# A change to a kernel

A Trainium2 kernel in Tile for eight cores. Each change is traced through the code before it is run; then its result is given, and at the end why.

## The inputs

From the reference program:

~~~python
D_MODEL = 2048
BATCH = 1
SEQ = 256
DEPTH = 1
CHUNK = 64
M_WIDTH = D_MODEL // 2
R_WIDTH = D_MODEL - M_WIDTH
M_HEADS = 4
M_HEAD_DIM = M_WIDTH // M_HEADS
R_BLOCKS = 8
R_BLOCK_DIM = R_WIDTH // R_BLOCKS
CONV_WIDTH = 4
LRU_C = 8.0
N_GROUPS = 4
EXPERTS_PER_GROUP = 8
N_EXPERTS = N_GROUPS * EXPERTS_PER_GROUP
TOP_K = 2
D_EXPERT = D_MODEL // 4
MOE_BLOCK = 128
EPS = 1e-6
IN_SPLITS = [M_WIDTH, M_WIDTH, M_WIDTH, M_WIDTH, M_HEADS, M_HEADS, R_WIDTH, R_WIDTH]
IN_WIDTH = sum(IN_SPLITS)
kernel_name = 'hybrid_mlstm_rglru_hmoe_block'
_first_inputs = setup_float32
_narrow_inputs = setup_float32
~~~

The reference program's inputs, by name, type and shape, before any split over the cores:

~~~text
x: bfloat16 [1, 256, 2048]
c: bfloat16 [1, 2048]
w_ada: bfloat16 [1, 2048, 12288]
b_ada: bfloat16 [1, 12288]
w_in: bfloat16 [1, 2048, 6152]
b_gates: bfloat16 [1, 8]
conv_qk: bfloat16 [1, 4, 2048]
mh_norm_g: bfloat16 [1, 1024]
lru_conv_w: bfloat16 [1, 4, 1024]
lru_conv_b: bfloat16 [1, 1024]
w_lru_a: bfloat16 [1, 8, 128, 128]
b_lru_a: bfloat16 [1, 1024]
w_lru_x: bfloat16 [1, 8, 128, 128]
b_lru_x: bfloat16 [1, 1024]
lru_lambda: bfloat16 [1, 1024]
lru_norm_g: bfloat16 [1, 1024]
w_out: bfloat16 [1, 2048, 2048]
w_group: bfloat16 [1, 2048, 4]
b_group: bfloat16 [1, 4]
w_router: bfloat16 [1, 2048, 32]
b_router: bfloat16 [1, 32]
w_e_gate: bfloat16 [1, 32, 2048, 512]
w_e_up: bfloat16 [1, 32, 2048, 512]
w_e_down: bfloat16 [1, 32, 512, 2048]
final_g: bfloat16 [2048]
~~~

## The kernel

This version passes the check below. Parts that the changes do not touch are left out, as marked.

~~~python
import numpy as np
from contextlib import ExitStack
from concourse import bass, mybir
BF = mybir.dt.bfloat16
F32 = mybir.dt.float32
I32 = mybir.dt.int32
OP = mybir.AluOpType
AF = mybir.ActivationFunctionType
AX = mybir.AxisListType
A4 = ("core_a", "core_b")
A8 = ("core_a", "core_b", "hbm")
ALL = [list(range(8))]
EPS = 1e-6
LN64 = 4.1588830833596715
def input_shard_spec():
    return {
        "mh_norm_g": (None, A4),
        "lru_conv_w": (None, None, A4),
        "lru_conv_b": (None, A4),
        "b_lru_a": (None, A4),
        "b_lru_x": (None, A4),
        "lru_lambda": (None, A4),
# ... lines 23 to 30 left out
def kernel(tc, ins, outs):
    nc = tc.nc
    V, S, G, T, Y = nc.vector, nc.scalar, nc.gpsimd, nc.tensor, nc.sync
# ... lines 34 to 39 left out
    h4 = pid // 2
    par = pid % 2
    with tc.sbuf_pool(name="cst", bufs=1) as cst, tc.sbuf_pool(name="wring", bufs=11) as wring, \
            tc.sbuf_pool(name="big", bufs=3) as big, tc.sbuf_pool(name="sm", bufs=2) as sm, \
            tc.psum_pool(name="pa", bufs=4) as pa, tc.psum_pool(name="pb", bufs=4) as pb:
        def bank(pool=pb):
            return pool.tile([128, 512], F32, name="bank")
        def wtile():
            return wring.tile([128, 4096], BF, name="w")
        def bigt(dt=BF):
            return big.tile([128, 4096], BF, name="bigt")
        ag1 = cst.tile([128, 8, 4], F32, name="ag1")
        agh = cst.tile([128, 8, 38], F32, name="agh")
        yall = cst.tile([128, 8, 2, 256], BF, name="yall")
        x1all = cst.tile([128, 8, 2, 256], BF, name="x1all")
        lgall = cst.tile([128, 8, 2, 37], F32, name="lgall")
        rs = yall
        fin = x1all
        fss = cst.tile([128, 8, 2], F32, name="fss")
        stream = []
        def dep(inst, other, sync=False):
            tc.add_manual_dep(inst.ins, other.ins.name, mybir.DependencyInfo(mybir.DependencyClass.Sync if sync else mybir.DependencyClass.NoSync, mybir.DependencyReason.DATA), reason="order")
        def bulk1(out, in_, **kw):
            d = Y.dma_start(out=out, in_=in_, **kw)
            if len(stream) >= 4:
                dep(d, stream[-4], True)
            stream.append(d)
        def bulk(out, in_, split, **kw):
            for q in range(4):
                if split == 1 and out.shape[1] == 2:
                    o, i = out[:, q // 2, (q % 2) * 1024:(q % 2 + 1) * 1024], in_[:, q // 2, (q % 2) * 1024:(q % 2 + 1) * 1024]
                else:
                    w = out.shape[1] // 4
                    o, i = out[:, q * w:(q + 1) * w], in_[:, q * w:(q + 1) * w]
                bulk1(o, i, **kw)
        def table(name, after):
            p = S.preload_act_table_set(name)
            if after is not None:
                dep(p, after)
            return p
        cT = cst.tile([128, 16], BF, name="cT")
        Y.dma_start(out=cT[:], in_=ins["c"][0].rearrange("(p a) -> p a", a=16))
        prow = cst.tile([14, 256], BF, name="prow")
        cq = ins["conv_qk"][0].rearrange("j (g c) -> j g c", g=2)
        Y.dma_start(out=prow[0:4, :], in_=cq[:, 0, bass.ds(h4 * 256, 256)])
        x_sb = big.tile([128, 2, 2048], BF, name="bigt")
# ... lines 86 to 88 left out
        idf = cst.tile([128, 128], F32, name="idf")
        G.memset(idf[:], 0.0)
        G.affine_select(out=idf[:], in_=idf[:], compare_op=OP.not_equal, fill=1.0, base=0, pattern=[[-1, 128]], channel_multiplier=1)
        brow = cst.tile([6, 256], BF, name="brow")
# ... lines 93 to 98 left out
        wada = {}
        def load_ada(s):
            t = wtile()
            v = t[:].rearrange("p (a c) -> p a c", c=256)
            bulk(v, wav[:, :, s, bass.ds(pid, 1), :].rearrange("p a r c -> p a (r c)"), 8)
            wada[s] = v
        load_ada(1)
        load_ada(0)
        wr = cst.tile([128, 2, 36], BF, name="wr")
        bg = cst.tile([1, 8], BF, name="bg")
        brt = cst.tile([1, 36], BF, name="brt")
        fgb = cst.tile([128, 256], BF, name="fgb")
        wlr = cst.tile([128, 2, 2, 128], BF, name="wlr")
        oh = cst.tile([128, 16], F32, name="oh")
        xsh = cst.tile([128, 2, 256], BF, name="xsh")
        wiv = ins["w_in"][0].rearrange("(a p) c -> p a c", p=128)
        c0 = par * 4104
        def load_in(c, cond=None):
            t = wtile()
            v = t[:].rearrange("p (a c) -> p a c", c=256)
            kw = {} if cond is None else dict(cond=cond)
            bulk(v, wiv[:, :, bass.ds(c, 256)], 8, **kw)
            return v
        evn = par < 1
        wA = load_in(h4 * 256 + c0)
        wB = load_in(h4 * 256 + c0 + 1024)
        wg = cst.tile([128, 16, 8], BF, name="wg")
# ... lines 126 to 130 left out
        wD = load_in(h4 * 256 + 3072, evn)
        wC = load_in(h4 * 256 + 2048, evn)
# ... lines 133 to 158 left out
        idb = cst.tile([128, 128], BF, name="idb")
        V.tensor_copy(idb[:], idf[:])
        onef = cst.tile([128, 128], F32, name="onef")
        V.memset(onef[:], 1.0)
        oneb = cst.tile([128, 256], BF, name="oneb")
        V.memset(oneb[:], 1.0)
        e6 = cst.tile([6, 6, 2], BF, name="e6")
        V.memset(e6[:], 0.0)
        V.tensor_copy(e6[:, :, 0], idf[0:6, 0:6])
        upf = cst.tile([128, 128], F32, name="upf")
        G.affine_select(out=upf[:], in_=onef[:], compare_op=OP.is_ge, fill=0.0, base=0, pattern=[[1, 128]], channel_multiplier=-1)
        sub = cst.tile([128, 128], BF, name="sub")
        G.affine_select(out=sub[:], in_=oneb[:, 0:128], compare_op=OP.is_gt, fill=0.0, base=0, pattern=[[1, 128]], channel_multiplier=-1)
        neg = cst.tile([128, 128], F32, name="neg")
        V.tensor_scalar(neg[:], upf[:], -1e30, 1e30, OP.mult, OP.add)
        iot = cst.tile([128, 256], BF, name="iot")
        G.iota(iot[:], pattern=[[1, 256]], base=1, channel_multiplier=0, allow_small_or_imprecise_dtypes=True)
        epst = cst.tile([128, 3], F32, name="epst")
# ... lines 177 to 179 left out
        eps = epst[:, 0:1]
        def rsq(out, ssum, scale, tb=None):
            i = S.activation(out, ssum, AF.Ln, bias=eps, scale=scale)
            if tb is not None:
                dep(i, tb)
            return S.activation(out, out, AF.Exp, scale=-0.5)
        with tc.collective(replica_groups=ALL, sems=11, shared_outs=[ag1[:], agh[:], yall[:], x1all[:], lgall[:], fss[:]]) as cc:
            ct = sm.tile([128, 16], F32, name="ct")
# ... lines 188 to 191 left out
            cs = sm.tile([128, 16], F32, name="cs")
            V.tensor_tensor(cs[:], ct[:], cT[:], OP.mult)
            chl = cst.tile([128, 16, 2], BF, name="chl")
            V.tensor_copy(chl[:, :, 0], cs[:])
            V.tensor_tensor(chl[:, :, 1], cs[:], chl[:, :, 0], OP.subtract)
            mod = cst.tile([128, 6, 2], F32, name="mod")
            def adaln(segs, after=None):
                p = bank()
                pv = p[:, 0:24].rearrange("p (s i k) -> p s i k", s=6, i=2)
                for s in segs:
                    for i in range(2):
                        m = T.matmul(pv[:, s, i, :], brow[:, i * 128:(i + 1) * 128], e6[:, s, :], start=True, stop=False)
                        if after is not None:
                            dep(m, after)
                        for a in range(16):
                            after_ = T.matmul(pv[:, s, i, :], wada[s][:, a, i * 128:(i + 1) * 128], chl[:, a, :], start=False, stop=(a == 15))
                lo, hi = min(segs), max(segs) + 1
                V.tensor_reduce(mod[:, lo:hi, :].rearrange("p s i -> p (s i)"), pv[:, lo:hi].rearrange("p s i k -> p (s i) k"), AX.X, OP.add)
                return after_
            ss = cst.tile([128, 3], F32, name="ss")
            rst = cst.tile([128, 2], F32, name="rst")
            sq = big.tile([128, 2, 2048], BF, name="bigt")
# ... lines 214 to 219 left out
            for t in range(2):
                V.tensor_scalar(xn[:, t], x_sb[:, t], rst[:, t:t + 1], None, OP.mult)
            xT_t = bigt()
            xT = xT_t[:].rearrange("p (a c) -> p a c", c=256)
            lastT = None
            for g in range(4):
                pt = bank(pa)
                pv = pt[:].bitcast(BF).rearrange("p (a t c) -> p a t c", a=4, t=2)
                for k in range(4):
                    for t in range(2):
                        i = T.transpose(pv[:, k, t, :], xn[:, t, (4 * g + k) * 128:(4 * g + k + 1) * 128], idb[:])
                        if lastT is not None:
                            dep(i, lastT)
                        lastT = i
                if g % 2 == 0:
                    V.tensor_copy(xT_t[:, g * 1024:(g + 1) * 1024], pt[:].bitcast(BF))
                else:
                    S.copy(xT_t[:, g * 1024:(g + 1) * 1024], pt[:].bitcast(BF))
                if g == 0:
                    lastT = adaln([1], lastT)
                if g == 2:
                    lastT = adaln([0], lastT)
            my1 = cst.tile([128, 4], F32, name="my1")
            V.tensor_scalar(my1[:, 0:2], mod[:, 1, :], 1.0, None, OP.add)
            V.tensor_copy(my1[:, 2:4], mod[:, 0, :])
            inc = cc.remote_dma_broadcast_einops(ag1[:], my1[:], remote_sem=cc.sems[0], repeat="R p f -> S p R f")
            warm = bank()
            for _ in range(14):
                i = T.matmul(warm[:, 0:256], idb[:], xT[:, 0], start=True, stop=True)
                dep(i, lastT)
                lastT = i
            mxs = ExitStack()
            mx = mxs.enter_context(tc.sbuf_pool(name="mx", bufs=1, reuse_waits="tile"))
            pc = cst.tile([128, 2, 14], F32, name="pc")
            ptp = bank()
            for i in range(2):
                T.transpose(ptp[:].bitcast(BF)[:, i * 14:(i + 1) * 14], prow[:, i * 128:(i + 1) * 128], idb[0:14, 0:14])
            V.tensor_copy(pc[:].rearrange("p i c -> p (i c)"), ptp[:].bitcast(BF)[:, 0:28])
            dg = mx.tile([128, 2, 2, 4, 128], BF, name="dg")
            for k in range(2):
                for i in range(2):
                    for j in range(4):
                        G.tensor_scalar(dg[:, k, i, j], idb[:], pc[:, i, 4 * k + j:4 * k + j + 1], None, OP.mult)
            ls = cst.tile([128, 2], F32, name="ls")
            lab = sm.tile([128, 2], F32, name="lab")
            V.scalar_tensor_tensor(lab[:], pc[:, :, 12], -1.0, pc[:, :, 12], OP.mult, OP.max)
            S.activation(lab[:], lab[:], AF.Exp, scale=-1.0)
            S.activation(lab[:], lab[:], AF.Ln, bias=onef[:, 0:1])
            V.scalar_tensor_tensor(ls[:], pc[:, :, 12], 0.0, lab[:], OP.min, OP.subtract)
            V.tensor_scalar(ls[:], ls[:], 4.0, None, OP.mult)
            rawA = mx.tile([128, 2, 259], BF, name="rawA")
            rawB = mx.tile([128, 2, 259], BF, name="rawB")
            V.memset(rawA[:, :, 0:3], 0.0)
            V.memset(rawB[:, :, 0:3], 0.0)
            cc.wait_inc(cc.sems[0], inc, acquire=[ag1[:]])
            hnT_t = bigt()
            hnT = hnT_t[:].rearrange("p (a c) -> p a c", c=256)
            for a in range(16):
                r, i = a // 2, a % 2
                if a % 4 != 3:
                    V.tensor_scalar(hnT[:, a], xT[:, a], ag1[:, r, i:i + 1], ag1[:, r, 2 + i:3 + i], OP.mult, OP.add)
                else:
                    S.activation(hnT[:, a], xT[:, a], AF.Identity, bias=ag1[:, r, 2 + i:3 + i], scale=ag1[:, r, i:i + 1])
            def inproj(w, raw, after):
                ps = [bank(pa), bank(pa)]
                for a in range(16):
                    for i in range(2):
                        m = T.matmul(ps[i][:, 0:256], w[:, a, i * 128:(i + 1) * 128], hnT[:, a], start=(a == 0), stop=(a == 15))
                        if after is not None:
                            dep(m, after)
                            after = None
                V.tensor_copy(raw[:, 0, 3:259], ps[0][:, 0:256])
                S.copy(raw[:, 1, 3:259], ps[1][:, 0:256])
                return m
            def conv(k, raw, p):
                for i in range(2):
                    for j in range(4):
                        T.matmul(p[:, i * 256:(i + 1) * 256], dg[:, k, i, j, :], raw[:, i, j:j + 256], start=(j == 0), stop=(j == 3))
            m = inproj(wA, rawA, lastT)
            gp = bank()
            for t in range(2):
                dep(T.matmul(gp[:, t * 8:t * 8 + 8], oneb[0:1, 0:128], bg[0:1, :], start=True, stop=False), m)
                for a in range(16):
                    T.matmul(gp[:, t * 8:t * 8 + 8], hnT[:, a, t * 128:(t + 1) * 128], wg[:, a, :], start=False, stop=(a == 15))
            cvA = bank()
            conv(0, rawA, cvA)
            inproj(wB, rawB, None)
            ysend = cst.tile([128, 2, 256], BF, name="ysend")
            gm = mx.tile([128, 2, 2, 4], F32, name="gm")
            V.tensor_tensor(gm[:].rearrange("p t k c -> p (t k) c"), gp[:, 0:16].rearrange("p (t c) -> p t c", c=4),
                            oh[:, 8:12].unsqueeze(1).broadcast_to([128, 4, 4]), OP.mult)
            gif = mx.tile([128, 2, 2], F32, name="gif")
            V.tensor_reduce(gif[:].rearrange("p t k -> p (t k)"), gm[:].rearrange("p t k c -> p (t k) c"), AX.X, OP.add)
            ig, fg = gif[:, :, 0], gif[:, :, 1]
            lf = mx.tile([128, 2], F32, name="lf")
            ab = mx.tile([128, 2], F32, name="ab")
            V.scalar_tensor_tensor(ab[:], fg, -1.0, fg, OP.mult, OP.max)
            S.activation(ab[:], ab[:], AF.Exp, scale=-1.0)
            S.activation(ab[:], ab[:], AF.Ln, bias=onef[:, 0:1])
            V.scalar_tensor_tensor(lf[:], fg, 0.0, ab[:], OP.min, OP.subtract)
            lfb = mx.tile([128, 2, 128], F32, name="lfb")
            for t in range(2):
                V.tensor_scalar(lfb[:, t], onef[:], lf[:, t:t + 1], None, OP.mult)
            fp = bank()
            T.matmul(fp[:, 0:1], upf[:], lf[:, 0:1], start=True, stop=True)
            T.matmul(fp[:, 1:2], onef[:], lf[:, 0:1], start=True, stop=False)
            T.matmul(fp[:, 1:2], upf[:], lf[:, 1:2], start=False, stop=True)
            T.matmul(fp[:, 256:384], lfb[:, 0], upf[:], start=True, stop=True)
            T.matmul(fp[:, 384:512], lfb[:, 0], onef[:], start=True, stop=False)
            T.matmul(fp[:, 384:512], lfb[:, 1], upf[:], start=False, stop=True)
            ac = mx.tile([128, 2], F32, name="ac")
            V.tensor_tensor(ac[:], ig, fp[:, 0:2], OP.subtract)
            acb = mx.tile([128, 2], F32, name="acb")
            V.tensor_scalar(acb[:], ac[:], -LN64, None, OP.add)
            dgA = mx.tile([128, 2, 128], F32, name="dgA")
            for t in range(2):
                V.tensor_scalar(dgA[:, t], idf[:], ac[:, t:t + 1], None, OP.mult)
            ap = bank()
            for t in range(2):
                T.matmul(ap[:, t * 128:(t + 1) * 128], onef[:], dgA[:, t], start=True, stop=True)
            zer = mx.tile([128, 256], F32, name="zer")
            V.memset(zer[:], 0.0)
            M = mx.tile([128, 256], F32, name="M")
            V.tensor_tensor_scan(M[:], ap[:, 0:256], zer[:], 0.0, OP.max, OP.max)
            X = mx.tile([128, 3, 128], F32, name="X")
# ... lines 345 to 347 left out
            E = mx.tile([128, 3, 128], F32, name="E")
            S.activation(E[:, 0:2], X[:, 0:2], AF.Exp, bias=acb[:, 0:1], scale=-1.0)
            S.activation(E[:, 2], X[:, 2], AF.Exp, bias=acb[:, 1:2], scale=-1.0)
            emb = mx.tile([128, 256], F32, name="emb")
            V.tensor_tensor(emb[:], M[:], fp[:, 256:512], OP.add)
            lastE = S.activation(emb[:], emb[:], AF.Exp, scale=-1.0)
            xr = mx.tile([128, 2, 256], F32, name="xr")
            xrb = mx.tile([128, 2, 256], BF, name="xrb")
            for i in range(2):
                V.tensor_scalar(xr[:, i], cvA[:, i * 256:(i + 1) * 256], pc[:, i, 9:10], None, OP.add)
                S.activation(xrb[:, i], cvA[:, i * 256:(i + 1) * 256], AF.Identity, bias=pc[:, i, 9:10])
            with tc.If(evn) as cnd:
                tb = table("exp_and_others", lastE)
                cvB = bank()
                conv(1, rawB, cvB)
                qk = []
                for k, p in enumerate((cvA, cvB)):
                    th = mx.tile([128, 512], F32, name=f"th{k}")
                    dep(S.activation(th[:], p[:], AF.Tanh, scale=0.5), tb)
                    qt = mx.tile([128, 2, 256], BF, name=f"qk{k}")
                    V.scalar_tensor_tensor(qt[:].rearrange("p i c -> p (i c)"), th[:], 1.0, p[:], OP.add, OP.mult)
                    qk.append(qt)
                op_ = bank()
                og = mx.tile([128, 2, 256], F32, name="og")
                gh = mx.tile([128, 2], F32, name="gh")
                V.tensor_scalar(gh[:], pc[:, :, 8], 0.5, None, OP.mult)
                for i in range(2):
                    for a in range(16):
                        mo = T.matmul(op_[:, i * 256:(i + 1) * 256], wD[:, a, i * 128:(i + 1) * 128], hnT[:, a], start=(a == 0), stop=(a == 15))
                ta = S.activation(og[:].rearrange("p i c -> p (i c)"), op_[:], AF.Tanh, scale=0.5)
                tb = table("natural_log_exp_and_others", ta)
                for i in range(2):
                    V.tensor_scalar(og[:, i], og[:, i], 1.0, gh[:, i:i + 1], OP.add, OP.mult)
                sp = bank()
                for i in range(2):
                    m = T.matmul(sp[:, 0:256], qk[1][:, i, 0:128], qk[0][:, i, :], start=(i == 0), stop=(i == 1))
                    if i == 0:
                        dep(m, mo)
                for i in range(2):
                    m = T.matmul(sp[:, 256:384], qk[1][:, i, 128:256], qk[0][:, i, 128:256], start=(i == 0), stop=(i == 1))
                P = mx.tile([128, 3, 128], BF, name="P")
                V.tensor_tensor(P[:].rearrange("p a c -> p (a c)"), sp[:, 0:384], E[:].rearrange("p a c -> p (a c)"), OP.mult)
                vp = bank(pa)
                dn = bank(pa)
                va = mx.tile([128, 2, 256], BF, name="va")
                for t in range(2):
                    for a in range(16):
                        m_ = T.matmul(vp[:, t * 256:(t + 1) * 256], hnT[:, a, t * 128:(t + 1) * 128], wC[:, a, :], start=(a == 0), stop=(a == 15))
                        if t == 0 and a == 0:
                            dep(m_, m)
                    if t == 0:
                        V.tensor_copy(va[:, 0], vp[:, 0:256])
                        T.matmul(dn[:, 0:128], oneb[:, 0:128], P[:, 0], start=True, stop=True)
                        T.matmul(dn[:, 128:256], oneb[:, 0:128], P[:, 1], start=True, stop=False)
                        T.matmul(dn[:, 128:256], oneb[:, 0:128], P[:, 2], start=False, stop=True)
                den = mx.tile([128, 256], F32, name="den")
                V.scalar_tensor_tensor(den[:], dn[:, 0:256], -1.0, emb[:], OP.mult, OP.max)
                V.tensor_tensor(den[:], dn[:, 0:256], den[:], OP.max)
                V.scalar_tensor_tensor(den[:], den[:], EPS, den[:], OP.mult, OP.mult)
                S.copy(va[:, 1], vp[:, 256:512])
                nT = bank(pa)
                for i in range(2):
                    vi = [va[:, t, i * 128:(i + 1) * 128] for t in range(2)]
                    T.matmul(nT[:, i * 256:i * 256 + 128], vi[0], P[:, 0], start=True, stop=True)
                    T.matmul(nT[:, i * 256 + 128:i * 256 + 256], vi[0], P[:, 1], start=True, stop=False)
                    T.matmul(nT[:, i * 256 + 128:i * 256 + 256], vi[1], P[:, 2], start=False, stop=True)
                nsq = mx.tile([128, 2, 256], BF, name="nsq")
                S.activation(nsq[:].rearrange("p i c -> p (i c)"), nT[:], AF.Square)
                nog = mx.tile([128, 2, 256], F32, name="nog")
                V.tensor_tensor(nog[:].rearrange("p i c -> p (i c)"), nT[:], og[:].rearrange("p i c -> p (i c)"), OP.mult)
                sn = bank(pa)
                for i in range(2):
                    T.matmul(sn[:, 0:256], oneb[:, 0:128], nsq[:, i], start=(i == 0), stop=(i == 1))
                V.scalar_tensor_tensor(den[:], sn[:, 0:256], 1.0 / 256, den[:], OP.mult, OP.add)
                dep(S.activation(den[:], den[:], AF.Ln, bias=epst[:, 2:3]), tb)
                S.activation(den[:], den[:], AF.Exp, scale=-0.5)
                for i in range(2):
                    V.tensor_tensor(ysend[:, i], nog[:, i], den[:], OP.mult)
            with cnd.Else():
                tb = table("exp_and_others", lastE)
                hb = mx.tile([128, 2, 2], F32, name="hb")
                V.tensor_scalar(hb[:], pc[:, :, 10:12], 0.5, None, OP.mult)
                tg = []
                for k in range(2):
                    p = bank()
                    tt = mx.tile([128, 2, 256], F32, name=f"tg{k}")
                    for i in range(2):
                        T.matmul(p[:, i * 256:(i + 1) * 256], wlr[:, k, i, :], xrb[:, i, :], start=True, stop=True)
                        dep(S.activation(tt[:, i], p[:, i * 256:(i + 1) * 256], AF.Tanh, bias=hb[:, i, k:k + 1], scale=0.5), tb)
                    tg.append(tt)
                la = tg[0]
                aa = mx.tile([128, 2, 256], F32, name="og")
# ... lines 440 to 442 left out
                ge = mx.tile([128, 2, 256], F32, name="th0")
                gq = mx.tile([128, 2, 256], F32, name="th1")
                V.scalar_tensor_tensor(gq[:], gr, 0.044715, gr, OP.mult, OP.mult)
                V.scalar_tensor_tensor(gq[:], gq[:], 1.0, gr, OP.add, OP.mult)
                tl_ = mx.tile([128, 2, 256], F32, name="tl")
                t1 = S.activation(tl_[:], la[:], AF.Tanh, scale=0.5)
                t2 = S.activation(ge[:], gq[:], AF.Tanh, scale=0.7978845608028654)
                tb = table("natural_log_exp_and_others", t2)
                dep(tb, t1)
                V.tensor_scalar(tl_[:], tl_[:], -1.0, 1e-18, OP.mult, OP.max)
                dep(S.activation(tl_[:], tl_[:], AF.Ln), tb)
                S.activation(tl_[:], tl_[:], AF.Exp, scale=0.5)
                dep(S.activation(aa[:], la[:], AF.Exp), tb)
                G.tensor_scalar(ge[:], ge[:], 0.5, 0.5, OP.mult, OP.add)
# ... lines 457 to 461 left out
                ysq = mx.tile([128, 2, 256], BF, name="nsq")
                sp = bank()
                rr = mx.tile([128, 2, 256], F32, name="nog")
# ... lines 465 to 478 left out
            sc2 = cst.tile([128, 2], F32, name="sc2")
            V.tensor_scalar(sc2[:], mod[:, 4, :], 1.0, None, OP.add)
            xshT = cst.tile([128, 2, 256], F32, name="xshT")
# ... lines 482 to 486 left out
            wrf = cst.tile([128, 2, 36], F32, name="wrf")
            V.tensor_copy(wrf[:], wr[:])
            b8 = cst.tile([1, 36], F32, name="b8")
            V.tensor_scalar(b8[:], brt[:], 0.125, None, OP.mult)
            wsc = cst.tile([128, 2, 36], F32, name="wsc")
            for i in range(2):
                V.tensor_scalar(wsc[:, i], wrf[:, i], sc2[:, i:i + 1], None, OP.mult)
            payh = cst.tile([128, 38], F32, name="payh")
# ... lines 495 to 497 left out
            for i in range(2):
                shb = lt.tile([128, 128], F32, name="shb")
# ... lines 500 to 504 left out
            x1T = cst.tile([128, 2, 256], F32, name="x1T")
            x1b = cst.tile([128, 2, 256], BF, name="x1b")
            sqT = lt.tile([128, 2, 256], F32, name="sqT", bufs=1)
            xsT = lt.tile([128, 2, 256], BF, name="xsT", bufs=1)
# ... lines 509 to 518 left out
            pay = cst.tile([128, 2, 37], F32, name="pay")
# ... lines 520 to 535 left out
            rot = [0]
            def nxt():
                rot[0] += 1
                return P8[5 + rot[0] % 3]
            cc.wait_inc(cc.sems[2], inch, acquire=[agh[:]])
            lb = lt.tile([128, 36], F32, name="lb", bufs=1)
            V.tensor_reduce(lb[:], agh[:, :, 2:38].rearrange("p r c -> p c r"), AX.X, OP.add)
            cc.wait_inc(cc.sems[4], incl, acquire=[lgall[:]])
            lg = lt.tile([128, 2, 37], F32, name="lg", bufs=1)
            V.tensor_reduce(lg[:].rearrange("p t c -> p (t c)"), lgall[:].rearrange("p r t c -> p (t c) r"), AX.X, OP.add)
            r2 = cst.tile([128, 2], F32, name="r2")
            rsq(r2[:], lg[:, :, 36], 1.0 / 2048)
            L = lt.tile([128, 2, 36], F32, name="L", bufs=1)
            for t in range(2):
                V.scalar_tensor_tensor(L[:, t], lg[:, t, 0:36], r2[:, t:t + 1], lb[:], OP.mult, OP.add)
            gx = lt.tile([128, 2], F32, name="gx", bufs=1)
            V.tensor_reduce(gx[:], L[:, :, 0:4], AX.X, OP.max)
            ge = lt.tile([128, 2, 4], F32, name="gexp", bufs=1)
            V.tensor_tensor(ge[:], L[:, :, 0:4], gx[:].unsqueeze(2).broadcast_to([128, 2, 4]), OP.subtract)
            pen = lt.tile([128, 2, 4], F32, name="pen", bufs=1)
            V.tensor_scalar(pen[:], ge[:], 0.0, -1e30, OP.is_lt, OP.mult)
            S.activation(ge[:], ge[:], AF.Exp)
            Lm = lt.tile([128, 2, 4, 8], F32, name="Lm", bufs=1)
            for t in range(2):
                V.tensor_tensor(Lm[:, t], L[:, t, 4:36].rearrange("p (g e) -> p g e", g=4), pen[:, t].unsqueeze(2).broadcast_to([128, 4, 8]), OP.add)
            m8 = lt.tile([128, 2, 8], F32, name="m8", bufs=1)
            for t in range(2):
                V.max(m8[:, t], Lm[:, t].rearrange("p g e -> p (g e)"))
            sel = lt.tile([128, 2, 32], F32, name="sel", bufs=1)
            ms = lt.tile([128, 2, 4], F32, name="ms", bufs=1)
            msb = lt.tile([128, 2, 4], BF, name="msb", bufs=1)
            tmp = lt.tile([128, 8, 8], F32, name="tmp", bufs=1)
            tmp2 = lt.tile([128, 8, 8], F32, name="tmp2", bufs=1)
# ... lines 569 to 581 left out
            ci = cst.tile([1, 4], I32, name="ci")
            V.tensor_scalar(ci[:], pp[0:1, 8:12], 64.0, None, OP.max)
            ps_ = lt.tile([128, 2, 4], F32, name="ps_", bufs=1)
            V.scalar_tensor_tensor(ps_[:].rearrange("p t g -> p (t g)"), pp[:, 0:8], 1.0, ms[:].rearrange("p t g -> p (t g)"), OP.add, OP.mult)
            Sel = lt.tile([128, 4, 2, 256], BF, name="Sel", bufs=1)
            Wsl = lt.tile([128, 4, 2, 256], BF, name="Wsl", bufs=1)
            def select(j, after=None):
                for t in range(2):
                    i = V.tensor_scalar(Sel[:, j, t], iot[:], ps_[:, t, j:j + 1], r2[:, t:t + 1], OP.is_equal, OP.mult)
                    if after is not None:
                        dep(i, after)
            select(0)
            nm = lt.tile([128, 2], F32, name="nm", bufs=1)
            V.tensor_scalar(nm[:], m8[:, :, 0], -1.0, None, OP.mult)
            Pe = lt.tile([128, 2, 32], F32, name="Pe", bufs=1)
            es = lt.tile([128, 2], F32, name="es", bufs=1)
            gs = lt.tile([128, 2], F32, name="gs", bufs=1)
# ... lines 599 to 605 left out
            ws = lt.tile([128, 2, 4], F32, name="ws", bufs=1)
# ... lines 607 to 611 left out
            acc = lt.tile([128, 2, 2048], BF, name="acc", bufs=1)
            y0s = lt.tile([128, 4, 2048], BF, name="y0s", bufs=1)
            pcs = lt.tile([128, 4, 2, 128], BF, name="pcs", bufs=1)
# ... lines 615 to 620 left out
            def dmm(j, o, l, rr_, **kw):
                if j < 0:
                    T.matmul(o, l, rr_, **kw)
                    return
                rg, mv = regs[j]
                m = T.matmul(o.shape_from_register(rg), l, rr_.shape_from_register(rg), **kw)
                tc.add_manual_dep(m.ins, mv.ins.name, mybir.DependencyInfo(mybir.DependencyClass.NoSync, mybir.DependencyReason.DATA), reason="shape")
            def gather(j):
                xg_t = bigt()
                xg = xg_t[:].rearrange("p (a c) -> p a c", c=256)
# ... lines 631 to 640 left out
                return xg, last
            def slotT(j, st, out):
                pt = nxt()
                for t in range(2):
                    T.transpose(pt[:].bitcast(BF)[:, t * 128:(t + 1) * 128], Wsl[:, j, t, st * 128:(st + 1) * 128], idb[:])
                V.tensor_copy(out.rearrange("p t c -> p (t c)"), pt[:].bitcast(BF)[:, 0:256])
            def combine(js, t, ps, acc_first, stop):
                for c in range(4):
                    p = ps[c]
                    if acc_first:
                        T.matmul(p[:], idb[:], acc[:, t, c * 512:(c + 1) * 512], start=True, stop=False)
                    for q in js:
                        T.matmul(p[:], pcs[:, q, t, :], y0s[:, q, c * 512:(c + 1) * 512], start=(not acc_first and q == js[0]), stop=(stop and q == js[-1]))
            def evict(o, p, c):
                if c % 2:
                    V.tensor_copy(o, p[:])
                else:
                    S.copy(o, p[:])
            def down(j, hh, st, y):
                if j == 3 and st == 0:
                    ps4 = P8[5:8] + P8[0:1]
# ... lines 662 to 680 left out
            for j in range(4):
                slotT(j, 0, pcs[:, j])
                hh = lt.tile([128, 4, 256], BF, name="hh")
                for ht in range(4):
# ... lines 685 to 688 left out
                    si = lt.tile([128, 256], F32, name="si")
# ... lines 690 to 694 left out
                with tc.If(calls[j] > 128):
                    y1 = lt.tile([128, 2048], BF, name="y1", bufs=1)
                    down(j, hh, 1, y1)
                    p1 = lt.tile([128, 2, 128], BF, name="p1", bufs=1)
# ... lines 699 to 725 left out
            x1 = lt.tile([128, 2, 256], F32, name="x1", bufs=1)
            g2b = lt.tile([128, 256], F32, name="g2b", bufs=1)
# ... lines 728 to 733 left out
            for i in range(2):
                dgt = lt.tile([128, 128], F32, name="shb")
# ... lines 736 to 738 left out
            zb = cst.tile([128, 2, 256], BF, name="zb")
            zs = cst.tile([128, 2], F32, name="zs")
            ob = big.tile([128, 2, 2048], BF, name="bigt")
            ov = outs[0][0].rearrange("(t p) c -> p t c", p=128)
            incs = []
            for t in range(2):
# ... lines 745 to 748 left out
                z = lt.tile([128, 256], F32, name="z")
                V.tensor_tensor(z[:], p[:, 0:256], g2b[:], OP.mult)
                V.tensor_tensor(z[:], z[:], x1[:, t], OP.add)
                dmp = lt.tile([128, 256], F32, name="dmp")
# ... lines 753 to 757 left out
            for t in range(2):
                inc, inc2 = incs[t]
                cc.wait_inc(cc.sems[9 + t], inc2, acquire=[fss[:, :, t:t + 1]])
                fs = lt.tile([128, 1], F32, name="fs")
                V.tensor_reduce(fs[:], fss[:, :, t], AX.X, OP.add)
                fr = lt.tile([128, 1], F32, name="fr")
# ... lines 764 to 771 left out
~~~

## The check

Each version is built for the chip and then run in the instruction-level simulator with its race detector on. The run must end, and the outputs must be finite and agree with the reference within bounds. A version can fail by a data race, a semaphore race, a deadlock, NaN or inf, wrong values, a read of memory that it has not written, or a refusal by the build. The simulator fills memory that was never written with NaN and refuses most reads of bytes that still belong to an earlier tile. Tile gives a tile its slot at its first write; tiles of one tag take their slots in the order in which the code first writes them, while other ready work may be reordered; a deadlock over slots is found when the kernel is built.

## Change 1, to the kernel above

~~~diff
--- before.py
+++ after.py
@@ -128,8 +128,8 @@
         G.dma_start(out=bg[:], in_=ins["b_gates"][:])
         Y.dma_start(out=wlr[:, 0], in_=ins["w_lru_a"][0].rearrange("n c d -> c n d"), cond=par > 0)
         Y.dma_start(out=wlr[:, 1], in_=ins["w_lru_x"][0].rearrange("n c d -> c n d"), cond=par > 0)
+        wC = load_in(h4 * 256 + 2048, evn)
         wD = load_in(h4 * 256 + 3072, evn)
-        wC = load_in(h4 * 256 + 2048, evn)
         Y.dma_start(out=xsh[:], in_=xv[:, :, bass.ds(pid * 256, 256)])
         G.dma_start(out=wr[:, :, 0:4], in_=ins["w_group"][0].rearrange("(i p) c -> p i c", p=128))
         G.dma_start(out=wr[:, :, 4:36], in_=ins["w_router"][0].rearrange("(i p) c -> p i c", p=128))
@@ -221,7 +221,7 @@
                 V.tensor_scalar(xn[:, t], x_sb[:, t], rst[:, t:t + 1], None, OP.mult)
             xT_t = bigt()
             xT = xT_t[:].rearrange("p (a c) -> p a c", c=256)
-            lastT = None
+            lastT = adaln([1])
             for g in range(4):
                 pt = bank(pa)
                 pv = pt[:].bitcast(BF).rearrange("p (a t c) -> p a t c", a=4, t=2)
@@ -233,40 +233,36 @@
                         lastT = i
                 if g % 2 == 0:
                     V.tensor_copy(xT_t[:, g * 1024:(g + 1) * 1024], pt[:].bitcast(BF))
+                elif g == 1:
+                    S.copy(xT_t[:, g * 1024:(g + 1) * 1024], pt[:].bitcast(BF))
                 else:
-                    S.copy(xT_t[:, g * 1024:(g + 1) * 1024], pt[:].bitcast(BF))
-                if g == 0:
-                    lastT = adaln([1], lastT)
-                if g == 2:
+                    V.tensor_copy(xT_t[:, 3072:3584], pt[:].bitcast(BF)[:, 0:512])
+                    S.copy(xT_t[:, 3584:4096], pt[:].bitcast(BF)[:, 512:1024])
+                if g == 1:
                     lastT = adaln([0], lastT)
             my1 = cst.tile([128, 4], F32, name="my1")
             V.tensor_scalar(my1[:, 0:2], mod[:, 1, :], 1.0, None, OP.add)
             V.tensor_copy(my1[:, 2:4], mod[:, 0, :])
             inc = cc.remote_dma_broadcast_einops(ag1[:], my1[:], remote_sem=cc.sems[0], repeat="R p f -> S p R f")
-            warm = bank()
-            for _ in range(14):
-                i = T.matmul(warm[:, 0:256], idb[:], xT[:, 0], start=True, stop=True)
-                dep(i, lastT)
-                lastT = i
             mxs = ExitStack()
             mx = mxs.enter_context(tc.sbuf_pool(name="mx", bufs=1, reuse_waits="tile"))
             pc = cst.tile([128, 2, 14], F32, name="pc")
             ptp = bank()
             for i in range(2):
-                T.transpose(ptp[:].bitcast(BF)[:, i * 14:(i + 1) * 14], prow[:, i * 128:(i + 1) * 128], idb[0:14, 0:14])
+                lastP = T.transpose(ptp[:].bitcast(BF)[:, i * 14:(i + 1) * 14], prow[:, i * 128:(i + 1) * 128], idb[0:14, 0:14])
+                dep(lastP, lastT)
+                lastT = lastP
             V.tensor_copy(pc[:].rearrange("p i c -> p (i c)"), ptp[:].bitcast(BF)[:, 0:28])
+            warm = bank()
+            for _ in range(16):
+                i = T.matmul(warm[:, 0:256], idb[:], xT[:, 0], start=True, stop=True)
+                dep(i, lastT)
+                lastT = i
             dg = mx.tile([128, 2, 2, 4, 128], BF, name="dg")
             for k in range(2):
                 for i in range(2):
                     for j in range(4):
                         G.tensor_scalar(dg[:, k, i, j], idb[:], pc[:, i, 4 * k + j:4 * k + j + 1], None, OP.mult)
-            ls = cst.tile([128, 2], F32, name="ls")
-            lab = sm.tile([128, 2], F32, name="lab")
-            V.scalar_tensor_tensor(lab[:], pc[:, :, 12], -1.0, pc[:, :, 12], OP.mult, OP.max)
-            S.activation(lab[:], lab[:], AF.Exp, scale=-1.0)
-            S.activation(lab[:], lab[:], AF.Ln, bias=onef[:, 0:1])
-            V.scalar_tensor_tensor(ls[:], pc[:, :, 12], 0.0, lab[:], OP.min, OP.subtract)
-            V.tensor_scalar(ls[:], ls[:], 4.0, None, OP.mult)
             rawA = mx.tile([128, 2, 259], BF, name="rawA")
             rawB = mx.tile([128, 2, 259], BF, name="rawB")
             V.memset(rawA[:, :, 0:3], 0.0)
@@ -277,10 +273,18 @@
             for a in range(16):
                 r, i = a // 2, a % 2
                 if a % 4 != 3:
-                    V.tensor_scalar(hnT[:, a], xT[:, a], ag1[:, r, i:i + 1], ag1[:, r, 2 + i:3 + i], OP.mult, OP.add)
+                    lasth = V.tensor_scalar(hnT[:, a], xT[:, a], ag1[:, r, i:i + 1], ag1[:, r, 2 + i:3 + i], OP.mult, OP.add)
                 else:
                     S.activation(hnT[:, a], xT[:, a], AF.Identity, bias=ag1[:, r, 2 + i:3 + i], scale=ag1[:, r, i:i + 1])
-            def inproj(w, raw, after):
+            ls = cst.tile([128, 2], F32, name="ls")
+            lab = sm.tile([128, 2], F32, name="lab")
+            lamf = V.scalar_tensor_tensor(lab[:], pc[:, :, 12], -1.0, pc[:, :, 12], OP.mult, OP.max)
+            S.activation(lab[:], lab[:], AF.Exp, scale=-1.0)
+            lastlam = S.activation(lab[:], lab[:], AF.Ln, bias=onef[:, 0:1])
+            V.scalar_tensor_tensor(ls[:], pc[:, :, 12], 0.0, lab[:], OP.min, OP.subtract)
+            V.tensor_scalar(ls[:], ls[:], 4.0, None, OP.mult)
+            dep(lamf, lasth)
+            def inproj(w, raw, after, mid=None):
                 ps = [bank(pa), bank(pa)]
                 for a in range(16):
                     for i in range(2):
@@ -288,6 +292,8 @@
                         if after is not None:
                             dep(m, after)
                             after = None
+                    if a == 9 and mid is not None:
+                        after = mid(m)
                 V.tensor_copy(raw[:, 0, 3:259], ps[0][:, 0:256])
                 S.copy(raw[:, 1, 3:259], ps[1][:, 0:256])
                 return m
@@ -300,10 +306,7 @@
             for t in range(2):
                 dep(T.matmul(gp[:, t * 8:t * 8 + 8], oneb[0:1, 0:128], bg[0:1, :], start=True, stop=False), m)
                 for a in range(16):
-                    T.matmul(gp[:, t * 8:t * 8 + 8], hnT[:, a, t * 128:(t + 1) * 128], wg[:, a, :], start=False, stop=(a == 15))
-            cvA = bank()
-            conv(0, rawA, cvA)
-            inproj(wB, rawB, None)
+                    m = T.matmul(gp[:, t * 8:t * 8 + 8], hnT[:, a, t * 128:(t + 1) * 128], wg[:, a, :], start=False, stop=(a == 15))
             ysend = cst.tile([128, 2, 256], BF, name="ysend")
             gm = mx.tile([128, 2, 2, 4], F32, name="gm")
             V.tensor_tensor(gm[:].rearrange("p t k c -> p (t k) c"), gp[:, 0:16].rearrange("p (t c) -> p t c", c=4),
@@ -315,18 +318,21 @@
             ab = mx.tile([128, 2], F32, name="ab")
             V.scalar_tensor_tensor(ab[:], fg, -1.0, fg, OP.mult, OP.max)
             S.activation(ab[:], ab[:], AF.Exp, scale=-1.0)
-            S.activation(ab[:], ab[:], AF.Ln, bias=onef[:, 0:1])
+            tb = table("exp_and_others", S.activation(ab[:], ab[:], AF.Ln, bias=onef[:, 0:1]))
+            dep(tb, lastlam)
             V.scalar_tensor_tensor(lf[:], fg, 0.0, ab[:], OP.min, OP.subtract)
             lfb = mx.tile([128, 2, 128], F32, name="lfb")
             for t in range(2):
                 V.tensor_scalar(lfb[:, t], onef[:], lf[:, t:t + 1], None, OP.mult)
             fp = bank()
-            T.matmul(fp[:, 0:1], upf[:], lf[:, 0:1], start=True, stop=True)
-            T.matmul(fp[:, 1:2], onef[:], lf[:, 0:1], start=True, stop=False)
-            T.matmul(fp[:, 1:2], upf[:], lf[:, 1:2], start=False, stop=True)
-            T.matmul(fp[:, 256:384], lfb[:, 0], upf[:], start=True, stop=True)
-            T.matmul(fp[:, 384:512], lfb[:, 0], onef[:], start=True, stop=False)
-            T.matmul(fp[:, 384:512], lfb[:, 1], upf[:], start=False, stop=True)
+            def cums(after):
+                dep(T.matmul(fp[:, 0:1], upf[:], lf[:, 0:1], start=True, stop=True), after)
+                T.matmul(fp[:, 1:2], onef[:], lf[:, 0:1], start=True, stop=False)
+                T.matmul(fp[:, 1:2], upf[:], lf[:, 1:2], start=False, stop=True)
+                T.matmul(fp[:, 256:384], lfb[:, 0], upf[:], start=True, stop=True)
+                T.matmul(fp[:, 384:512], lfb[:, 0], onef[:], start=True, stop=False)
+                return T.matmul(fp[:, 384:512], lfb[:, 1], upf[:], start=False, stop=True)
+            m = inproj(wB, rawB, m, cums)
             ac = mx.tile([128, 2], F32, name="ac")
             V.tensor_tensor(ac[:], ig, fp[:, 0:2], OP.subtract)
             acb = mx.tile([128, 2], F32, name="acb")
@@ -336,7 +342,9 @@
                 V.tensor_scalar(dgA[:, t], idf[:], ac[:, t:t + 1], None, OP.mult)
             ap = bank()
             for t in range(2):
-                T.matmul(ap[:, t * 128:(t + 1) * 128], onef[:], dgA[:, t], start=True, stop=True)
+                dep(T.matmul(ap[:, t * 128:(t + 1) * 128], onef[:], dgA[:, t], start=True, stop=True), m)
+            cvA = bank()
+            conv(0, rawA, cvA)
             zer = mx.tile([128, 256], F32, name="zer")
             V.memset(zer[:], 0.0)
             M = mx.tile([128, 256], F32, name="M")
@@ -346,18 +354,12 @@
             V.tensor_copy(X[:, 1], M[:, 128:256])
             V.tensor_tensor(X[:, 2], M[:, 128:256], neg[:], OP.add)
             E = mx.tile([128, 3, 128], F32, name="E")
-            S.activation(E[:, 0:2], X[:, 0:2], AF.Exp, bias=acb[:, 0:1], scale=-1.0)
+            dep(S.activation(E[:, 0:2], X[:, 0:2], AF.Exp, bias=acb[:, 0:1], scale=-1.0), tb)
             S.activation(E[:, 2], X[:, 2], AF.Exp, bias=acb[:, 1:2], scale=-1.0)
             emb = mx.tile([128, 256], F32, name="emb")
             V.tensor_tensor(emb[:], M[:], fp[:, 256:512], OP.add)
             lastE = S.activation(emb[:], emb[:], AF.Exp, scale=-1.0)
-            xr = mx.tile([128, 2, 256], F32, name="xr")
-            xrb = mx.tile([128, 2, 256], BF, name="xrb")
-            for i in range(2):
-                V.tensor_scalar(xr[:, i], cvA[:, i * 256:(i + 1) * 256], pc[:, i, 9:10], None, OP.add)
-                S.activation(xrb[:, i], cvA[:, i * 256:(i + 1) * 256], AF.Identity, bias=pc[:, i, 9:10])
             with tc.If(evn) as cnd:
-                tb = table("exp_and_others", lastE)
                 cvB = bank()
                 conv(1, rawB, cvB)
                 qk = []
@@ -367,73 +369,92 @@
                     qt = mx.tile([128, 2, 256], BF, name=f"qk{k}")
                     V.scalar_tensor_tensor(qt[:].rearrange("p i c -> p (i c)"), th[:], 1.0, p[:], OP.add, OP.mult)
                     qk.append(qt)
-                op_ = bank()
+                vp = bank(pa)
+                va = mx.tile([128, 2, 256], BF, name="va")
+                for t in range(2):
+                    for a in range(16):
+                        m = T.matmul(vp[:, t * 256:(t + 1) * 256], hnT[:, a, t * 128:(t + 1) * 128], wC[:, a, :], start=(a == 0), stop=(a == 15))
+                    if t:
+                        S.copy(va[:, 1], vp[:, 256:512])
+                    else:
+                        V.tensor_copy(va[:, 0], vp[:, 0:256])
+                sp = bank()
+                for i in range(2):
+                    m_ = T.matmul(sp[:, 0:256], qk[1][:, i, 0:128], qk[0][:, i, :], start=(i == 0), stop=(i == 1))
+                    if i == 0:
+                        dep(m_, m)
+                for i in range(2):
+                    m = T.matmul(sp[:, 256:384], qk[1][:, i, 128:256], qk[0][:, i, 128:256], start=(i == 0), stop=(i == 1))
+                P = mx.tile([128, 3, 128], BF, name="P")
+                V.tensor_tensor(P[:].rearrange("p a c -> p (a c)"), sp[:, 0:384], E[:].rearrange("p a c -> p (a c)"), OP.mult)
                 og = mx.tile([128, 2, 256], F32, name="og")
                 gh = mx.tile([128, 2], F32, name="gh")
                 V.tensor_scalar(gh[:], pc[:, :, 8], 0.5, None, OP.mult)
-                for i in range(2):
-                    for a in range(16):
-                        mo = T.matmul(op_[:, i * 256:(i + 1) * 256], wD[:, a, i * 128:(i + 1) * 128], hnT[:, a], start=(a == 0), stop=(a == 15))
-                ta = S.activation(og[:].rearrange("p i c -> p (i c)"), op_[:], AF.Tanh, scale=0.5)
-                tb = table("natural_log_exp_and_others", ta)
-                for i in range(2):
-                    V.tensor_scalar(og[:, i], og[:, i], 1.0, gh[:, i:i + 1], OP.add, OP.mult)
-                sp = bank()
-                for i in range(2):
-                    m = T.matmul(sp[:, 0:256], qk[1][:, i, 0:128], qk[0][:, i, :], start=(i == 0), stop=(i == 1))
-                    if i == 0:
-                        dep(m, mo)
-                for i in range(2):
-                    m = T.matmul(sp[:, 256:384], qk[1][:, i, 128:256], qk[0][:, i, 128:256], start=(i == 0), stop=(i == 1))
-                P = mx.tile([128, 3, 128], BF, name="P")
-                V.tensor_tensor(P[:].rearrange("p a c -> p (a c)"), sp[:, 0:384], E[:].rearrange("p a c -> p (a c)"), OP.mult)
-                vp = bank(pa)
+                def oproj(i, lo, hi, p, after):
+                    for a in range(lo, hi):
+                        m = T.matmul(p[:, 0:256], wD[:, a, i * 128:(i + 1) * 128], hnT[:, a], start=(a == 0), stop=(a == 15))
+                        if after is not None:
+                            dep(m, after)
+                            after = None
+                    return m
+                ops = [bank(pa), bank(pa)]
+                m = oproj(0, 0, 8, ops[0], m)
                 dn = bank(pa)
-                va = mx.tile([128, 2, 256], BF, name="va")
-                for t in range(2):
-                    for a in range(16):
-                        m_ = T.matmul(vp[:, t * 256:(t + 1) * 256], hnT[:, a, t * 128:(t + 1) * 128], wC[:, a, :], start=(a == 0), stop=(a == 15))
-                        if t == 0 and a == 0:
-                            dep(m_, m)
-                    if t == 0:
-                        V.tensor_copy(va[:, 0], vp[:, 0:256])
-                        T.matmul(dn[:, 0:128], oneb[:, 0:128], P[:, 0], start=True, stop=True)
-                        T.matmul(dn[:, 128:256], oneb[:, 0:128], P[:, 1], start=True, stop=False)
-                        T.matmul(dn[:, 128:256], oneb[:, 0:128], P[:, 2], start=False, stop=True)
+                dep(T.matmul(dn[:, 0:128], oneb[:, 0:128], P[:, 0], start=True, stop=True), m)
+                T.matmul(dn[:, 128:256], oneb[:, 0:128], P[:, 1], start=True, stop=False)
+                T.matmul(dn[:, 128:256], oneb[:, 0:128], P[:, 2], start=False, stop=True)
                 den = mx.tile([128, 256], F32, name="den")
-                V.scalar_tensor_tensor(den[:], dn[:, 0:256], -1.0, emb[:], OP.mult, OP.max)
-                V.tensor_tensor(den[:], dn[:, 0:256], den[:], OP.max)
-                V.scalar_tensor_tensor(den[:], den[:], EPS, den[:], OP.mult, OP.mult)
-                S.copy(va[:, 1], vp[:, 256:512])
-                nT = bank(pa)
+                d2 = mx.tile([128, 256], BF, name="d2")
+                nT = bank()
                 for i in range(2):
                     vi = [va[:, t, i * 128:(i + 1) * 128] for t in range(2)]
                     T.matmul(nT[:, i * 256:i * 256 + 128], vi[0], P[:, 0], start=True, stop=True)
                     T.matmul(nT[:, i * 256 + 128:i * 256 + 256], vi[0], P[:, 1], start=True, stop=False)
-                    T.matmul(nT[:, i * 256 + 128:i * 256 + 256], vi[1], P[:, 2], start=False, stop=True)
+                    m = T.matmul(nT[:, i * 256 + 128:i * 256 + 256], vi[1], P[:, 2], start=False, stop=True)
                 nsq = mx.tile([128, 2, 256], BF, name="nsq")
                 S.activation(nsq[:].rearrange("p i c -> p (i c)"), nT[:], AF.Square)
-                nog = mx.tile([128, 2, 256], F32, name="nog")
-                V.tensor_tensor(nog[:].rearrange("p i c -> p (i c)"), nT[:], og[:].rearrange("p i c -> p (i c)"), OP.mult)
-                sn = bank(pa)
-                for i in range(2):
-                    T.matmul(sn[:, 0:256], oneb[:, 0:128], nsq[:, i], start=(i == 0), stop=(i == 1))
-                V.scalar_tensor_tensor(den[:], sn[:, 0:256], 1.0 / 256, den[:], OP.mult, OP.add)
-                dep(S.activation(den[:], den[:], AF.Ln, bias=epst[:, 2:3]), tb)
+                V.scalar_tensor_tensor(den[:], dn[:, 0:256], -1.0, emb[:], OP.mult, OP.max)
+                V.tensor_tensor(den[:], dn[:, 0:256], den[:], OP.max)
+                V.scalar_tensor_tensor(d2[:], den[:], 256 * EPS, den[:], OP.mult, OP.mult)
+                m = oproj(0, 8, 16, ops[0], m)
+                ta = S.activation(og[:, 0], ops[0][:, 0:256], AF.Tanh, scale=0.5)
+                m = oproj(1, 0, 6, ops[1], m)
+                sn = bank()
+                for i in range(2):
+                    m_ = T.matmul(sn[:, 0:256], oneb[:, 0:128], nsq[:, i], start=(i == 0), stop=False)
+                    if i == 0:
+                        dep(m_, m)
+                m = T.matmul(sn[:, 0:256], idb[:], d2[:], start=False, stop=True)
+                ng = mx.tile([128, 2, 256], F32, name="nog")
+                for i in range(2):
+                    V.tensor_scalar(ng[:, i], nT[:, i * 256:(i + 1) * 256], gh[:, i:i + 1], None, OP.mult)
+                oproj(1, 6, 16, ops[1], m)
+                ta = S.activation(og[:, 1], ops[1][:, 0:256], AF.Tanh, scale=0.5)
+                tb = table("natural_log_exp_and_others", ta)
+                dep(S.activation(den[:], sn[:, 0:256], AF.Ln, bias=epst[:, 2:3], scale=1.0 / 256), tb)
                 S.activation(den[:], den[:], AF.Exp, scale=-0.5)
                 for i in range(2):
-                    V.tensor_tensor(ysend[:, i], nog[:, i], den[:], OP.mult)
+                    V.scalar_tensor_tensor(ng[:, i], og[:, i], 1.0, ng[:, i], OP.add, OP.mult)
+                for i in range(2):
+                    V.tensor_tensor(ysend[:, i], ng[:, i], den[:], OP.mult)
             with cnd.Else():
-                tb = table("exp_and_others", lastE)
+                xr = mx.tile([128, 2, 256], F32, name="xr")
+                xrb = mx.tile([128, 2, 256], BF, name="xrb")
+                for i in range(2):
+                    V.tensor_scalar(xr[:, i], cvA[:, i * 256:(i + 1) * 256], pc[:, i, 9:10], None, OP.add)
+                    S.activation(xrb[:, i], cvA[:, i * 256:(i + 1) * 256], AF.Identity, bias=pc[:, i, 9:10])
                 hb = mx.tile([128, 2, 2], F32, name="hb")
                 V.tensor_scalar(hb[:], pc[:, :, 10:12], 0.5, None, OP.mult)
                 tg = []
+                prev = tb
                 for k in range(2):
                     p = bank()
                     tt = mx.tile([128, 2, 256], F32, name=f"tg{k}")
                     for i in range(2):
                         T.matmul(p[:, i * 256:(i + 1) * 256], wlr[:, k, i, :], xrb[:, i, :], start=True, stop=True)
-                        dep(S.activation(tt[:, i], p[:, i * 256:(i + 1) * 256], AF.Tanh, bias=hb[:, i, k:k + 1], scale=0.5), tb)
+                        ii = S.activation(tt[:, i], p[:, i * 256:(i + 1) * 256], AF.Tanh, bias=hb[:, i, k:k + 1], scale=0.5)
+                        dep(ii, prev)
+                        prev = ii
                     tg.append(tt)
                 la = tg[0]
                 aa = mx.tile([128, 2, 256], F32, name="og")
@@ -446,9 +467,10 @@
                 V.scalar_tensor_tensor(gq[:], gq[:], 1.0, gr, OP.add, OP.mult)
                 tl_ = mx.tile([128, 2, 256], F32, name="tl")
                 t1 = S.activation(tl_[:], la[:], AF.Tanh, scale=0.5)
+                dep(t1, prev)
                 t2 = S.activation(ge[:], gq[:], AF.Tanh, scale=0.7978845608028654)
+                dep(t2, t1)
                 tb = table("natural_log_exp_and_others", t2)
-                dep(tb, t1)
                 V.tensor_scalar(tl_[:], tl_[:], -1.0, 1e-18, OP.mult, OP.max)
                 dep(S.activation(tl_[:], tl_[:], AF.Ln), tb)
                 S.activation(tl_[:], tl_[:], AF.Exp, scale=0.5)
~~~

### Trace

1. Inventory, in diff order.
 - `wC`/`wD` loads swapped: tag `w`, 11 slots.
 - `adaln([1])` moved before the transposes and `adaln([0])` to g=1: `pb` banks, `mod`.
 - Eviction of `pt` at g=3 split over V and S.
 - `warm` moved after `ptp`, 16 matmuls.
 - `ls`/`lab` moved after `hnT`.
 - `inproj` gains `mid`; `conv(0)` moved after `ap`; `cums` fills `fp` inside `inproj(wB)`.
 - Table load `exp_and_others` moved before the If.
 - If body reordered: `vp`, `sp`, `ops`, `dn`, `nT`, `sn`; new `d2`, `ng`.
 - `xr`, `xrb` moved into Else; Else starts from `prev = tb`.

2. Weight ring. Each `load_in` is a [128,4096] bf16 tile cut into four column quarters by `bulk`. The Y stream chains each piece on `stream[-4]`. The swap exchanges two adjacent tiles with the same condition `evn`, and both are read only under `tc.If(evn)`. Now `wC` is read first (`vp`) and `wD` later (`oproj`), matching the load order. The later loads are left out; no printed consumer of an earlier slot waits on a later load.

3. PE prologue. `adaln([1])` has `after=None`, needs `chl`, `brow`, `e6` and `wada[1]`, all written above. Its return value `after_` is the last matmul, so g=0 transposes follow it. At g=1 the last transpose is passed to `adaln([0], lastT)`, and g=2 follows that. `mod[:,1]` and `mod[:,0]` are both written before `my1` reads them. The chain runs only forward, so it has no cycle.

4. g=3 eviction. `xT_t[:, 3072:3584]` takes `pt` elements 0:512, and 3584:4096 takes 512:1024: the whole range is written once. Can V and S read the one bank of `pt` at once? The Trainium skill's PSUM page says reads by two engines on one bank and quadrant collide. Both are accesses of one tile, and Tile's bank tracker orders any two-engine pair in a bank, so this closes.

5. `ptp` and `warm`. Transposes of `prow` are chained to `lastT`, the 16 `warm` matmuls follow, and `inproj(wA, rawA, lastT)` follows the last. `warm` reads `xT[:, 0]`, written at g=0. `dep(lamf, lasth)` points to the V instruction for a=14, already issued in code; `ls` and `lab` keep their operands.

6. `inproj` with `mid`. For wB: a=0,i=0 depends on the last `gp` matmul; a=9 ends with `after = cums(m)`; a=10,i=0 depends on the last `fp` matmul; a=15 closes both groups. Does the interruption spoil the sums in `ps`? `fp` is another bank, so its start flags clear no bits there. Inside `fp` the groups 0:1, 1:2, 256:384, 384:512 run one after another, and a group is complete before the next start. `cums` waits for `lf` and `lfb`, which come from `gp` through V and S; none of these need wB's remaining matmuls. `fp` has all columns written that `ac` (0:2) and `emb` (256:512) read.

7. `pb` slots, four banks, in first-write order: adaln, adaln, `ptp`, `warm`, then `gp`, `fp`, `ap`, `cvA`. In the If: `cvB`, `sp`, `nT`, `sn`. `cvA` is now also read in Else (`xr`, `xrb`), so is its bank held across the whole If? If so, `cvB`, `sp`, `nT` take the banks of `gp` (last read `gm`), `fp` (`emb`) and `ap` (`M`). `sn` must then take the bank of `cvB`, whose last readers are `th1` and `qk1`, inside the same If. `sp` needs those, and `sn` comes after `sp`; the wait is satisfied without `sn`. No deadlock.

8. `pa` slots: the four `ps` banks of wA and wB are evicted into `rawA`, `rawB`. Then first writes are `vp`, `ops[0]`, `dn`, `ops[1]`: exactly four. No further `pa` tile is created in the If.

9. Split accumulations. `ops[0]` starts at a=0, runs to 7, pauses for `dn` and `nT`, then 8 to 15 with `start=(a == 0)` false. `ops[1]` runs 0 to 5, pauses for `sn`, then 6 to 15. Nothing else writes those banks in the pauses. `vp` t=1 starts after t=0 is complete, so the cleared bits are not needed.

10. Arithmetic. Old: `Ln(sn/256 + EPS*den² + epst2)`. New: `d2 = 256*EPS*den²`, added by `idb` to `sn`, then scale 1/256 and the same bias. These agree; bf16 of `d2` costs a relative part in a few hundred of a small term, and keeps fp32's exponent range. `sn` is start, no start, no start: the third matmul adds. `ng = nT*gh`, then `(og+1)*ng`, equals the old `nT*(og+1)*gh`. Each V instruction has at most one PSUM tensor input.

11. `den` is overwritten by the S `Ln` from `sn`; `sn` needs `d2`, whose instruction was the last reader of `den`. `d2` adds 512 bytes; the sum of the pools cannot be formed from the printed lines.

12. Else. `xr`, `xrb` are written before use, on the branch that uses them; the printed If never reads them. Which `tb` does `prev = tb` mean? Python has run the If body, so it is the If's `natural_log_exp_and_others` load, not the one before the If. Then `dep(ii, prev)` orders an Else instruction behind an If instruction.

13. Does step 12 break anything? The edge is NoSync on the same engine, so no semaphore wait is made on an instruction that odd cores skip, and the If precedes the Else. At run time odd cores enter with the set loaded before the If, which the Trainium skill's ScalarE page lists with exp and tanh. That page also says the compiler back end inserts a load wherever one is needed. The printed lines show no failure, though an odd edge remains.

14. Else chain: `ii` four times, `t1` after the last, `t2` after `t1`, `tb` after `t2`; the removed `dep(tb, t1)` is implied. No cycle.

15. Weighing. No fault follows from the printed lines. The riskiest access is `cvA` held into Else while `sn` asks for a fourth bank; `cvB`'s last read by `V.scalar_tensor_tensor(qt...)` closes it. The cross-branch `prev = tb` is the remaining doubt. The forecast is a pass.

Verdict before the run: it passes the check (chance of passing: 77 in 100).

### Result

The version deadlocked.

~~~text
concourse.bass_interp.DeadlockException: Deadlock detected!
Tile w_242 (needed by I-243, InstDMACopy from kernel.py::63) is waiting for a slot of tag 'w' (without tag= or offset=, a tile's tag is its name) of pool 'wring' (bufs=11); all of that tag's slots are held by w_181, w_186, w_196, w_201, w_206, w_211, w_216, w_222, w_227, w_232, w_237.
If the tiles on a line above must be live at the same time, raise bufs= for their tag or give some of them another tag.
Core 0, ins I-244, InstDMACopy from kernel.py::63 deadlocked waiting for instruction I-243, InstDMACopy from kernel.py::63 to start in instruction I-244
Core 0, ins I-245, InstDMACopy from kernel.py::63 deadlocked waiting for instruction I-244, InstDMACopy from kernel.py::63 to start in instruction I-245
Core 0, ins I-250, InstDMACopy from kernel.py::63 deadlocked waiting for instruction I-243, InstDMACopy from kernels/tile_own_c7208147608
~~~

## Trying a fix

Y's I-243 needs a twelfth slot of tag 'w'. Tile w_242 finds all 11 held, I-244 waits for I-243 and I-245 for I-244; the text is cut at I-250. By load spacing, w_181 and w_186 are likely wC and wD, both loaded under evn and read only in the If, so their slots return only once that block runs. The likely block: change 1 dropped the Else's own table load for `prev = tb`. In tracing, the If body has already rebound `tb` with `table("natural_log_exp_and_others", ta)`, so `dep(ii, prev)` ties an Else instruction to one inside the If, within one discrete scheduling unit. Step 12 saw the edge; step 13 dismissed it. `prev` must be the load before the If; renaming the If's load supplies this. No other printed cross-arm edge stands.

~~~diff
--- before.py
+++ after.py
@@ -431,6 +431,6 @@
                 oproj(1, 6, 16, ops[1], m)
                 ta = S.activation(og[:, 1], ops[1][:, 0:256], AF.Tanh, scale=0.5)
-                tb = table("natural_log_exp_and_others", ta)
-                dep(S.activation(den[:], sn[:, 0:256], AF.Ln, bias=epst[:, 2:3], scale=1.0 / 256), tb)
+                tbn = table("natural_log_exp_and_others", ta)
+                dep(S.activation(den[:], sn[:, 0:256], AF.Ln, bias=epst[:, 2:3], scale=1.0 / 256), tbn)
                 S.activation(den[:], den[:], AF.Exp, scale=-0.5)
                 for i in range(2):
~~~

With the rename, `prev = tb` names the `exp_and_others` load placed before the If, as the change intended, and no printed edge joins the arms. The Else still rebinds `tb` before the join, so later lines see the same object. No tile or slot is added. The risk is a different, hidden cause: `cvA` is held into the Else while `sn` asks for a bank of pb, or a left-out line blocks the If. Chance of passing: 72 in 100.

The patched version passed the check.

The run confirms that removing the edge between the arms lets the build finish and the check pass; it was not run on a chip. It does not test the reading of `w_181` and `w_186` as `wC` and `wD`, which rests on left-out lines. The patch cures the fault for the check and gives up no part of the change. Saving the earlier load under its own name for `prev` would also serve.

## Why change 1 failed

The rule, drawn from the code and from the failing and passing runs: an ordering edge must not run from one arm of an If/Else to the other. A NoSync edge waits on no semaphore, yet the build must still place it when it orders instructions. Before the change each arm made its own `tb` from `lastE`, outside both arms, and that protected the first `Tanh` of the Else.

On a chip. The build stops while the instructions are being ordered, so no program exists and nothing reaches a chip.

The trace in hindsight. Step 13 went wrong. Step 12 had found the place exactly, but step 13 closed it with "The edge is NoSync on the same engine, so no semaphore wait is made" and "the If precedes the Else". That answers what happens at run time. It was never checked whether the build could place the edge while ordering instructions.

The printed code gave a warning: before the change no printed `dep` crossed from arm to arm.

Step 2's reading of the ring swap stands, since the patched version keeps the swap and passes; the full ring was where the stall showed. Step 15 then ranked `cvA` above the edge and forecast a pass; its "No fault follows from the printed lines" is false, since the printed `prev = tb` makes the edge.

To carry over. When a change deletes an assignment inside an Else arm, check which earlier assignment the name now holds in Python order; if it is an instruction of the If arm, treat a `dep` on it, NoSync included, as a possible deadlock while the build orders instructions.
